# A change to a kernel

A Trainium2 kernel in Tile. Each change is traced through the code before it is run; then its result is given, and at the end why.

## The inputs

From the reference program:

~~~python
D_MODEL = 1024
BATCH = 1
SEQ = 256
DEPTH = 2
CTX_LEN = 256
GRID_W = 64
N_MIXERS = 3
E_BRANCH = 2 * D_MODEL
MLA_HEADS = D_MODEL // 64
MLA_NOPE = 128
MLA_ROPE = 64
MLA_V = 128
MLA_WIDTH = MLA_HEADS * MLA_V
MLA_Q_RANK = D_MODEL // 4
MLA_KV_RANK = D_MODEL // 8
MLA_SPLITS = (MLA_Q_RANK, MLA_Q_RANK + MLA_KV_RANK, MLA_Q_RANK + MLA_KV_RANK + MLA_ROPE)
MLA_IN = MLA_Q_RANK + MLA_KV_RANK + MLA_ROPE + MLA_WIDTH
ROPE_BASE = 10000.0
Q_BLOCK = 128
S5_GROUP = 16
S5_GROUPS = E_BRANCH // S5_GROUP
S5_STATE = 64
S5_CHUNK = 128
DT_MIN = 0.001
DT_MAX = 0.1
CONV_WIDTH = 31
CONV_PAD = CONV_WIDTH // 2
DEEPNORM_ALPHA = (2.0 * DEPTH) ** 0.25
DEEPNORM_BETA = (8.0 * DEPTH) ** -0.25
NORM_EPS = 1e-6
DEPTH_2 = 1
CHUNK = 64
LEFT_CHUNKS = 8
HEAD_DIM = 64
N_HEADS_A = 8
N_HEADS_B = 8
WIDTH_A = N_HEADS_A * HEAD_DIM
WIDTH_B = N_HEADS_B * HEAD_DIM
MAX_REL = 128
N_REL = 2 * MAX_REL + 1
QUERY_BLOCK = 128
D_FF = 2816
CONV_WIDTH_2 = 3
EPS = 1e-6
def setup_inputs(seed=0):
    out = dict(first_inputs(seed))
    for name, value in second_inputs(seed + 1).items():
        if name != "x":
            out[name + "_2"] = value
    return out
def setup_inputs(seed=0):
    import zlib
    import numpy as np
    out = dict(_drawn_inputs(seed))
    spreads = {}
    factors = {'ctx': 8.0,
     'c_ctx': 6.617,
     'b_mod': 8.0,
     'mla_w_in': 2.807,
     'mla_q_norm': 8.0,
     'mla_kv_norm': 8.0,
     'mla_w_uq': 6.922,
     'mla_w_uk': 7.618,
     'mla_w_uv': 2.925,
     'mla_w_out': 3.103,
     's5_w_in': 3.854,
     's5_lam_re': 64.0,
     's5_lam_im': 64.0,
     's5_log_dt': 64.0,
     's5_b_re': 64.0,
     's5_b_im': 64.0,
     's5_c_re': 64.0,
     's5_c_im': 64.0,
     's5_d': 4.21,
     's5_w_glu': 3.796,
     's5_b_glu': 8.0,
     's5_w_out': 3.754,
     'norm1_g_2': 5.758,
     'q_norm_g_2': 8.0,
     'k_norm_g_2': 8.0,
     'rel_bias_2': 3.764,
     'norm2_g_2': 3.782,
     'ffn_conv_b_2': 7.822}
    for name, (base, spread) in spreads.items():
        noise = np.random.default_rng([zlib.crc32(name.encode()), seed]).standard_normal(out[name].shape)
        drawn = base * np.exp(spread * noise) if base else spread * noise
        out[name] = __import__('jax').numpy.asarray(drawn.astype(out[name].dtype))
    for name, factor in factors.items():
        out[name] = (out[name] * factor).astype(out[name].dtype)
    return out
~~~

## The kernel

This version passes the check below. Parts that the changes do not touch are left out, as marked.

~~~python
import math
from contextlib import ExitStack
import numpy as np
import concourse.bass as bass
import concourse.bacc as bacc
import concourse.tile as tile
from concourse import mybir
from concourse.bass_utils import run_bass_kernel_spmd
F32 = mybir.dt.float32
F32R = mybir.dt.float32r
AF = mybir.ActivationFunctionType
ALU = mybir.AluOpType
AX = mybir.AxisListType
PSUM = bass.MemoryType.PSUM
DRAM = bass.MemoryType.DRAM
P = 128
D = 1024
KT = 8
NL = 256
NT = 512
HM = 16
ALPHA = 4.0 ** 0.25
EPS = 1e-6
MLA_SCALE = 192.0 ** -0.5
TWO_PI = 2.0 * math.pi
# ... lines 26 to 29 left out
ROUND = 1.5 * 2.0 ** 23
V_COND, V_BMOD, V_LN, V_NRM, V_QN, V_KVN = 0, 16, 64, 96, 112, 114
V_DSK, V_BGLU, V_QG, V_KG, V_CW, V_CB, V_END = 115, 147, 179, 180, 181, 313, 357
C_ID, C_BLK, C_TRI, C_CAU, C_COS, C_SIN, C_DG, C_END = 0, 128, 256, 384, 512, 768, 1024, 1040
PRE_LATE = 1
SUM_LAST = 2
WARM = (0, 0, 0, 0)
FR = 4
FRT = ("raw", "whi", "wlo", "raw")
FRK = (range(7), range(7, 8))
RAW_TILES = (8, 12, 9, 13, 10, 14, 11, 15)
RAW_TAGS = ("raw", "whi")
RUNS = (4,)
X2A = 4
FILLS = (3, 1, 2, 0, 1, 1, 0, 1, 1, 1, 1)
LNA = True
LNC = 2
NR = 2
TPM = (1, 2, 3, 4)
TOEP = 0
ZGM = 6
PREM = (1, 1, 1, 1, 1, 1, 0, 0)
HLL = False
NAT = (6, 8)
X1L = True
RK = ((0,0,None),(0,0,8),(1,0,None),(1,0,8))
TA = (4, 0, 5, 1, 6, 2, 7, 3)
RQ_AT = 10
ORD = ("p", "d", "s")
KS = (0, 0)
KVP = True
HALVES = ("T0", "B", "B", 0, 1, "F", "B", "B", "X", "R1", 2, 3, "T1")
S5_LATE = 16
LATE_AT = ()
SL1 = 1
SL2 = 1
GREST = 3
KB = 2
FIRST_OUT = 2
GFIRST = 1
GPACE = 12
BOTH = False
UB = True
TZ = 2
S5_EARLY = 10
S5_SPLIT = range(2, 8)
GLU_PLAIN = 3
GLU_EARLY = 6
# ... lines 78 to 80 left out
def _token_order():
    s, c = np.meshgrid(np.arange(4), np.arange(64), indexing="ij")
    return (4 * c + s).reshape(-1)
# ... lines 84 to 104 left out
def _feat(v):
    return np.asarray(v).reshape(-1, P).T
def _tiles(w, mb, ks=8):
    k, m = w.shape
    t = w.reshape(k // (P * ks), ks, P, m // mb, mb)
    return np.ascontiguousarray(t.transpose(3, 0, 2, 1, 4)).reshape(-1, P, ks * mb)
def _layout(a):
# ... lines 112 to 114 left out
    xs = np.concatenate([a["x"][0][tok], a["ctx"][0][tok]], axis=0)
    o["xT"] = np.ascontiguousarray(xs.T.reshape(KT, P, NT).transpose(1, 0, 2))
    o["cst"] = _constants()
    def mod_cols(l, j):
        return a["w_mod"][l][:, j * 512:(j + 1) * 512]
    groups = [[(0, 0), (0, 1), (0, 2), (0, 3)], [(0, 4), (0, 5), (1, 4), (1, 5)], [(1, 0), (1, 1), (1, 2), (1, 3)]]
    wm = np.stack([np.stack([mod_cols(*g[c]) for c in ((0, 2, 1, 3) if i == 0 else range(4))]) for i, g in enumerate(groups)])
    wm = wm.reshape(3, 2, 2, KT, P, 512).transpose(0, 3, 1, 4, 2, 5)
    o["wmod"] = np.ascontiguousarray(wm).reshape(48, P, 1024)
    bm = np.stack([np.stack([a["b_mod"][l][j * 512:(j + 1) * 512] for l, j in g]) for g in groups])
    bm = bm.reshape(3, 4, 4, P).transpose(3, 0, 2, 1).reshape(P, 48)
    cond = np.stack([a["c"][0], a["c_ctx"]]).reshape(2, KT, P).transpose(2, 1, 0).reshape(P, 16)
    ln = np.concatenate([_feat(a["ln_g"][0]), _feat(a["ln_b"][0]), _feat(a["ln_g"][1]), _feat(a["ln_b"][1])], axis=1)
    nrm = np.concatenate([_feat(a["norm1_g_2"][0]), _feat(a["norm2_g_2"][0])], axis=1)
    g64 = lambda v: np.concatenate([v, v]).reshape(P, 1)
    cw = a["ffn_conv_w_2"][0].reshape(3, 2, 22, P).transpose(3, 2, 1, 0).reshape(P, 132)
    cb = a["ffn_conv_b_2"][0].reshape(2, 22, P).transpose(2, 1, 0).reshape(P, 44)
    dsk = np.zeros((4, 32, 32), np.float32)
    dsk[:, :16] = a["s5_d"][0].reshape(32, 4, 16).transpose(1, 2, 0)
    dsk = dsk.reshape(P, 32)
    o["vec"] = np.ascontiguousarray(np.concatenate([
        cond, bm, ln, nrm, _feat(a["mla_q_norm"][0]), _feat(a["mla_kv_norm"][0]), dsk,
        _feat(a["s5_b_glu"][0].reshape(2, 16, P).transpose(1, 0, 2).reshape(-1)),
        g64(a["q_norm_g_2"][0]), g64(a["k_norm_g_2"][0]), cw, cb], axis=1))
    w = a["mla_w_in"][0]
    q, kv, kr, gate = w[:, :256], w[:, 256:384], w[:, 384:448], w[:, 448:]
    o["w_in1"] = _tiles(np.concatenate([kv, q, kr, kr, gate], axis=1), P)
    uq = a["mla_w_uq"][0].reshape(256, HM, 192)
    nope = uq[:, :, :128].transpose(1, 2, 0)
    uk = a["mla_w_uk"][0].transpose(1, 2, 0)
    fold = np.concatenate([nope, uk], axis=2).reshape(HM // 2, 2, P, 384).transpose(0, 2, 1, 3)
    o["w_fold"] = np.ascontiguousarray(fold).reshape(HM // 2, P, 768)
    rope = uq[:, :, 128:].reshape(2, P, 2, 4, 2, 64).transpose(2, 1, 3, 0, 4, 5)
    o["w_rope"] = np.ascontiguousarray(rope).reshape(2, P, 1024)
    uv = a["mla_w_uv"][0].reshape(P, 2, 8, P).transpose(1, 0, 2, 3)
    o["w_uv"] = np.ascontiguousarray(uv).reshape(2, P, 1024)
    o["w_out1"] = _tiles(a["mla_w_out"][0], P)
    st = lambda v: np.ascontiguousarray(v[0].transpose(0, 2, 1)).reshape(P, P)
    o["lam"] = np.ascontiguousarray(np.stack([
        st(a["s5_lam_re"]), st(a["s5_lam_im"]),
        np.broadcast_to(a["s5_log_dt"][0][:, None, :], (2, 64, P)).reshape(P, P)], axis=1))
    bt = lambda v: v[0].transpose(0, 2, 1, 3).reshape(P, 16, 128)
    ct = lambda v: v[0].transpose(0, 3, 1, 2).reshape(P, 16, 128)
    o["bc"] = np.ascontiguousarray(np.stack([
        bt(a["s5_b_re"]), bt(a["s5_b_im"]), ct(a["s5_c_re"]), ct(a["s5_c_im"])], axis=2).transpose(1, 0, 2, 3))
    o["w_u"] = _tiles(a["s5_w_in"][0], P)
    wg = a["s5_w_glu"][0].reshape(2048, 2, 16, P).transpose(0, 2, 1, 3).reshape(2048, 4096)
    o["w_glu"] = _tiles(wg, P)
    o["w_out2"] = _tiles(a["s5_w_out"][0], P)
    w = a["w_in_2"][0]
    sl = lambda j: w[:, 512 * j:512 * (j + 1)]
    o["w_qk"] = _tiles(np.concatenate([sl(0), sl(1), sl(3), sl(4)], axis=1), P)
    o["w_v"] = np.concatenate([_tiles(sl(2), 512, 2), _tiles(sl(5), 512, 2)])
    gg = w[:, 3072:].reshape(D, 2, KT, P).transpose(0, 2, 1, 3).reshape(D, 2048)
    o["w_gate"] = _tiles(gg, P)
    k_q = np.arange(256)[None, :] - 128 - np.arange(P)[:, None]
    idx = np.clip(-k_q, -128, 128) + 128
    o["relb"] = np.ascontiguousarray(a["rel_bias_2"][0][:, idx].transpose(1, 0, 2))
    br = np.stack([_tiles(a["w_branch_a_2"][0], 256, 4), _tiles(a["w_branch_b_2"][0], 256, 4)], axis=1)
    o["w_br"] = np.ascontiguousarray(br).reshape(8, P, 1024)
    o["w_out3"] = _tiles(a["w_out_2"][0], P)
    up = a["w_ffn_up_2"][0].reshape(D, 2, 22, P).transpose(0, 2, 1, 3).reshape(D, 5632)
    o["w_up"] = _tiles(up, P)
    o["w_dn0"] = _tiles(a["w_ffn_down_2"][0][:2048], P)
    o["w_dn1"] = _tiles(a["w_ffn_down_2"][0][2048:], P, 6)
    return o
class Builder:
    def __init__(self, tc, A, out, dbg=None):
        self.tc, self.nc, self.A, self.out = tc, tc.nc, A, out
        self.dbg = dbg or {}
        self.n = 0
    def t(self, pool, shape, dt=F32, tag=None, bufs=None):
        self.n += 1
        name = f"{tag or 'x'}_{self.n}"
        return pool.tile(list(shape), dt, name=name, tag=tag or name, bufs=bufs)
    def ps(self, tag="a", shape=(P, 512), dt=F32):
        return self.t(self.psp, shape, dt, tag, {"a": 4, "b": 2, "c": 2}[tag])
    def dump(self, name, ap):
        if name in self.dbg:
            self.nc.sync.dma_start(out=self.dbg[name], in_=ap)
    def mm(self, out, l, r, start, stop):
        self.last = self.ins(self.nc.tensor.matmul(out, l, r, start=start, stop=stop))
    @staticmethod
    def ins(x):
        return getattr(x, "ins", x)
    def mm3(self, out, l, r, start, stop):
        self.mm(out, l[0], r[0], start, False)
        self.mm(out, l[0], r[1], False, False)
        self.mm(out, l[1], r[0], False, stop)
    def split(self, hi, lo, src):
        self.nc.scalar.copy(hi, src)
        return self.tt(lo, src, hi.bitcast(F32), ALU.subtract)
    def stream(self, src, n):
        nc = self.nc
        raw = self.t(self.wp, [P, n], F32, "raw", 3)
        self.load = self.ins(nc.sync.dma_start(out=raw, in_=src))
        hi = self.t(self.wp, [P, n], F32R, "whi", 3)
        lo = self.t(self.wp, [P, n], F32R, "wlo", 3)
        self.split(hi, lo, raw)
        return hi, lo
    def unit(self, name, i, ks, mb):
        hi, lo = self.stream(self.A[name][i], ks * mb)
        v = lambda x: x.rearrange("p (k m) -> p k m", k=ks)
        return v(hi), v(lo)
    def linear(self, ps, name, i0, nu, ks, x, tok, start=True, stop=True, u0=0):
        for u in range(nu):
            hi, lo = self.unit(name, i0 + u, ks, P)
            for k in range(ks):
                kk = (u0 + u) * ks + k
                self.mm3(ps, (hi[:, k], lo[:, k]), (x[0][:, kk, tok], x[1][:, kk, tok]),
                         start and u == 0 and k == 0, stop and u == nu - 1 and k == ks - 1)
    def linear32(self, ps, name, i, x, tok):
        for _ in self.linears32([ps], name, [i], x, tok):
            pass
    def linears32(self, ps, name, ms, x, tok):
        raw = []
        for i in ms:
            raw.append(self.t(self.wp, [P, KT, P], F32, "raw", 3))
            self.nc.sync.dma_start(out=raw[-1].rearrange("p k m -> p (k m)"), in_=self.A[name][i])
        for k in range(KT):
            for w, p in zip(raw, ps):
                self.mm(p, w[:, k], x[:, k, tok], k == 0, k == KT - 1)
            yield
    def tt(self, out, a, b, op):
        return self.ins(self.nc.vector.tensor_tensor(out, a, b, op=op))
    def rstd(self, out, src, eps):
        if self.cols(out) > NL:
            self.nc.scalar.activation(out, src, AF.Ln, bias=eps)
            self.nc.scalar.activation(out, out, AF.Exp, scale=-0.5)
        else:
            self.nc.scalar.activation(out, src, AF.Sqrt, bias=eps)
            self.nc.vector.reciprocal(out, out)
    @staticmethod
    def cols(ap):
        return math.prod(ap.shape[1:])
    def early_table(self, pool, n, after):
        w = self.t(pool, [P, 1], F32, "warm", 1)
        self.nc.scalar.activation(w, after, AF.Ln if n > NL else AF.Sqrt, scale=0.0, bias=self.eps)
    def run(self):
        tc, nc = self.tc, self.nc
        with ExitStack() as es:
            self.cp = es.enter_context(tc.tile_pool(name="cst", bufs=1))
            self.wp = es.enter_context(tc.tile_pool(name="wts", bufs=3))
            self.big = es.enter_context(tc.tile_pool(name="big", bufs=1))
            self.psp = es.enter_context(tc.tile_pool(name="ps", bufs=1, space=PSUM))
            self.dp = es.enter_context(tc.tile_pool(name="dr", bufs=1, space=DRAM))
            self.consts()
            self.scratch()
            pool = lambda n, side=None: tc.tile_pool(name=n, bufs=1, side=side, reuse_waits="tile")
            with pool("l0") as self.l0:
                rest = self.region1(pool)
                with pool("att") as self.att:
                    self.mla_heads(rest)
            with pool("x1", "right") as xp:
                self.x1 = self.t(xp, [P, KT, NL])
                with pool("o0") as self.tmp:
                    self.mla_out(pool)
                with pool("l1") as self.l1:
                    self.s5()
                with pool("l1b") as self.l1:
                    self.s5_glu()
            with pool("b2") as self.b2:
                self.block2_attn()
            with pool("b3") as self.b3:
                self.block2_ffn()
    def s16(self, shape, dt=F32):
        return self.t(self.big, shape, dt, "s16", 5)
    def consts(self):
        nc, cp = self.nc, self.cp
        self.cst = self.t(cp, [P, C_END])
        self.vec = self.t(cp, [P, V_END])
        nc.sync.dma_start(out=self.vec, in_=self.A["vec"])
        nc.sync.dma_start(out=self.cst, in_=self.A["cst"])
        self.ident = self.cst[:, C_ID:C_ID + P]
        self.ones = {}
        for n in (1024, 256, 128):
            o = self.t(cp, [P, P])
            nc.gpsimd.memset(o, 1.0 / n)
            self.ones[n] = o
        e = self.t(cp, [P, 2])
        nc.gpsimd.memset(e[:, 0:1], EPS)
        nc.gpsimd.memset(e[:, 1:2], EPS / (ALPHA * ALPHA))
        self.eps, self.eps_a = e[:, 0:1], e[:, 1:2]
        self.cond = self.t(cp, [P, KT, 32])
        nc.gpsimd.memset(self.cond, 0.0)
        nc.scalar.activation(self.cond[:, :, 0:2], self.vec[:, 0:16].rearrange("p (k r) -> p k r", r=2), AF.Silu)
    def scratch(self):
        d = lambda shape, n: self.t(self.dp, shape, F32, n)
        self.BTd = d([16, P, 1024], "BTd")
        self.CCd = d([16, P, 1024], "CCd")
        self.Kd = d([P, 16, 112], "Kd")
        self.Td = d([P, 64, 64], "Td")
        self.FEd = d([P, 2304], "FEd")
        self.LAd = d([P, 24, P], "LAd")
        self.sgd = d([16, P, NL], "sgd")
        self.ud = d([P, 16, 4, P], "ud")
        self.yd = d([P, 16, 4, 64], "yd")
    def mod_steps(self, g):
        nc = self.nc
        ps = self.ps("a")
        for k in range(KT):
            for hf in range(2):
                raw = self.t(self.wp, [P, 2, 512], F32, "raw", 3)
                nc.sync.dma_start(out=raw.rearrange("p a b -> p (a b)"), in_=self.A["wmod"][(g * KT + k) * 2 + hf])
                for j in range(2):
                    c = 2 * hf + j
                    self.mm(ps[32 * c:32 * c + 32, :], self.cond[:, k, :], raw[:, j, :], k == 0, k == KT - 1)
            if k < KT - 1:
                yield
        rows = self.t(self.wp, [P, 512], F32, "raw", 3)
        nc.scalar.copy(rows, ps)
        pt = self.ps("c", (P, 4, 4, 32))
        for b in range(4):
            nc.tensor.transpose(pt[:, b].rearrange("p a b -> p (a b)"), rows[:, b * P:(b + 1) * P], self.ident)
        m = self.mods[g]
        bias = self.vec[:, V_BMOD + 16 * g:V_BMOD + 16 * g + 16].rearrange("p (b j) -> p b j", b=4)
        self.tt(m, pt[:, :, :, 0:2], bias.unsqueeze(3).to_broadcast([P, 4, 4, 2]), ALU.add)
        if g == 1:
            nc.vector.tensor_scalar(m, m, 1.0 / ALPHA, None, op0=ALU.mult)
        else:
            nc.vector.tensor_scalar(m[:, :, 2:4], m[:, :, 2:4], 1.0, None, op0=ALU.add)
        yield
    def mod_first(self, hf):
        nc = self.nc
        ps = self.ps("b")
        for k in range(4):
            for part in range(2):
                kk = k + 4 * part
                raw = self.gates[part][:, 2 * k:2 * k + 2]
                nc.sync.dma_start(out=raw.rearrange("p a b -> p (a b)"), in_=self.A["wmod"][2 * kk + hf])
                for j in range(2):
                    c = 2 * part + j
                    self.mm(ps[32 * c:32 * c + 32, :], self.cond[:, kk, :], raw[:, j, :], k == 0, k == 3)
            yield
        rows = self.t(self.wp, [P, 512], F32, "raw", 3)
        nc.scalar.copy(rows, ps)
        pt = self.ps("c", (P, 4, 4, 32))
        for b in range(4):
            nc.tensor.transpose(pt[:, b].rearrange("p a b -> p (a b)"), rows[:, b * P:(b + 1) * P], self.ident)
        m = self.mod0.rearrange("p b (j h) r -> p b j h r", h=2)[:, :, :, hf]
        bias = self.vec[:, V_BMOD:V_BMOD + 16].rearrange("p (b j h) -> p b j h", b=4, h=2)[:, :, :, hf]
        self.tt(m, pt[:, :, 0:2, 0:2], bias.unsqueeze(3).to_broadcast([P, 4, 2, 2]), ALU.add)
        self.tt(m, m, pt[:, :, 2:4, 0:2], ALU.add)
        nc.vector.tensor_scalar(m[:, :, 1], m[:, :, 1], 1.0, None, op0=ALU.add)
        yield
    def region1(self, pool):
        self.mods = [self.t(self.cp, [P, 4, 4, 2]) for _ in range(3)]
        self.mod0, self.modg, self.mod1 = self.mods
        with pool("l0t") as self.l0t, pool("keep") as keep:
            with pool("pre0") as pre:
                FE, L4 = self.s5_factors(keep, pre)
                gates = self.mla_in()
                next(gates)
            with pool("pre1") as pre:
                bg = self.s5_pre(FE, self.pre_tiles(pre), 0, S5_EARLY)
                next(bg)
                next(bg)
                next(bg)
                with self.tc.issue_after(self.first_loads):
                    self.nc.sync.dma_start(out=self.FEd[:, :2048], in_=FE.rearrange("p f r g s -> p (f r g s)"))
                    self.nc.sync.dma_start(out=self.FEd[:, 2048:], in_=L4.rearrange("p r g -> p (r g)"))
                for m in range(HM - GREST):
                    next(gates)
                    if m * (S5_EARLY - 3) // GPACE != (m + 1) * (S5_EARLY - 3) // GPACE:
                        next(bg, None)
                for _ in bg:
                    pass
        return gates
    @staticmethod
    def sh(m, kt, r):
        return m[:, kt % 4, kt // 4, r:r + 1]
    @staticmethod
    def sc(m, kt, r):
        return m[:, kt % 4, 2 + kt // 4, r:r + 1]
    def gt(self, l, kt, r):
        return self.modg[:, kt % 4, 2 * l + kt // 4, r:r + 1]
    def rope(self, pool, out, x, tag, bufs=2):
        nc = self.nc
        cos = self.cst[:, C_COS:C_COS + NL]
        sin = self.cst[:, C_SIN:C_SIN + NL]
        r = self.t(pool, [P, NL], F32, tag, bufs)
        nc.vector.stream_shuffle(r, x, [j + 16 if j < 16 else j - 16 for j in range(32)])
        self.tt(r, r, sin, ALU.mult)
        self.tt(out, x, cos, ALU.mult)
        self.tt(out, out, r, ALU.add)
    def mla_in(self):
        nc, l0 = self.nc, self.l0
        xT = self.s16([P, KT, NT])
        hh = self.s16([P, KT, NT], F32R)
        hl = self.s16([P, KT, NT], F32R)
        h = (hh, hl)
        al = slice(0, NT)
        def ready(hf):
            kts = range(4 * hf, 4 * hf + 4)
            for kt in kts:
                for r in range(2):
                    sl = slice(r * NL, (r + 1) * NL)
                    nc.vector.tensor_scalar(xT[:, kt, sl], xT[:, kt, sl], self.sc(self.mod0, kt, r), self.sh(self.mod0, kt, r),
                                            op0=ALU.mult, op1=ALU.add)
            for kt in kts:
                self.h_last = self.split(hh[:, kt], hl[:, kt], xT[:, kt])
        def load(hf):
            for kt in range(4 * hf, 4 * hf + 4):
                nc.sync.dma_start(out=xT[:, kt], in_=self.A["xT"][:, kt])
        def half(ps, i, hf, plain=False):
            w = self.A["w_in1"][i][:, 512 * hf:512 * hf + 512]
            if plain:
                raw = self.t(self.wp, [P, 512], F32, "raw", 3)
                nc.sync.dma_start(out=raw, in_=w)
            else:
                hi, lo = self.stream(w, 512)
            for k in range(4):
                kk, c = 4 * hf + k, slice(k * P, (k + 1) * P)
                if plain:
                    self.mm(ps, raw[:, c], xT[:, kk], kk == 0, kk == KT - 1)
                else:
                    self.mm3(ps, (hi[:, c], lo[:, c]), (hh[:, kk], hl[:, kk]), kk == 0, kk == KT - 1)
        self.gates = [self.s16([P, 8, NT]) for _ in range(2)]
        first = [self.ps() for _ in range(4)]
        with self.in_order(*ORD):
            fm = [self.mod_first(hf) for hf in range(2)]
            self.keep_busy(self.ones[256], KS[0])
            for _ in range(4):
                next(fm[0])
                self.keep_busy(self.ones[256], KS[1])
            load(0)
            for op in HALVES:
                if op == "T0":
                    next(fm[0])
                    self.tables(0)
                    ready(0)
                elif op == "F":
                    self.tables(1)
                elif op == "B":
                    next(fm[1])
                elif op[:1] == "K" if isinstance(op, str) else False:
                    self.keep_busy(self.ones[256], int(op[1:]))
                elif op == "X":
                    load(1)
                elif op == "R1":
                    next(fm[1])
                elif op == "T1":
                    ready(1)
                else:
                    half(first[op], op, 0, KVP and op == 0)
        mk = lambda shape: (self.t(l0, shape, F32R), self.t(l0, shape, F32R))
        self.ckv = mk([P, NT])
        self.V = mk([P, 4, P])
        self.qn = mk([P, 2, NT])
        self.kr = mk([P, NT])
        tmp = self.t(self.l0t, [P, NT], F32, "ltmp", 5)
        half(first[0], 0, 1, True)
        kv = self.t(self.l0t, [P, NT], F32, "ltmp", 5)
        nc.scalar.copy(kv, first[0])
        nc.scalar.activation(tmp, kv, AF.Square)
        pss = self.ps("b")
        self.mm(pss, self.ones[128], tmp, True, True)
        rs = self.t(self.l0t, [P, NT], F32, "ltmp", 5)
        self.rstd(rs, pss, self.eps)
        nc.vector.scalar_tensor_tensor(kv, kv, self.vec[:, V_KVN:V_KVN + 1], rs, op0=ALU.mult, op1=ALU.mult)
        self.split(self.ckv[0], self.ckv[1], kv)
        pt = self.ps("c", (P, 4, P))
        for j in range(4):
            nc.tensor.transpose(pt[:, j], kv[:, j * P:(j + 1) * P], self.ident)
        self.split(self.V[0], self.V[1], pt)
        qs, pss = [], self.ps("b")
        for j in range(2):
            ps = first[1 + j]
            half(ps, 1 + j, 1)
            q = self.t(self.l0t, [P, NT], F32, "ltmp", 5)
            nc.scalar.copy(q, ps)
            sq = self.t(self.l0t, [P, NT], F32, "ltmp", 5)
            nc.scalar.activation(sq, q, AF.Square)
            self.mm(pss, self.ones[256], sq, j == 0, j == 1)
            qs.append(q)
        rs = self.t(self.l0t, [P, NT], F32, "ltmp", 5)
        self.rstd(rs, pss, self.eps)
        for j in range(2):
            nc.vector.scalar_tensor_tensor(qs[j], qs[j], self.vec[:, V_QN + j:V_QN + j + 1], rs, op0=ALU.mult, op1=ALU.mult)
            self.split(self.qn[0][:, j], self.qn[1][:, j], qs[j])
        self.first_loads = self.load
        ps = first[3]
        half(ps, 3, 1)
        kr = self.t(self.l0t, [P, NT], F32, "ltmp", 5)
        nc.scalar.copy(kr, ps)
        kp = self.t(self.l0t, [P, NT], F32, "ltmp", 5)
        self.rope(self.l0t, kp[:, :NL], kr[:, :NL], "lrope")
        nc.vector.tensor_copy(kp[:, NL:], kr[:, NL:])
        self.split(self.kr[0], self.kr[1], kp)
        yield
        for m in range(HM):
            ps = self.ps()
            self.linear(ps, "w_in1", 4 + m, 1, KT, h, al)
            nc.scalar.activation(self.gates[m // 8][:, m % 8], ps, AF.Silu)
            yield
    def mla_heads(self, rest):
        nc, att = self.nc, self.att
        self.acts = []
        al = slice(0, P)
        lat, cx = slice(0, NL), slice(NL, NT)
        two = lambda x, a, b: (x[0][a, b], x[1][a, b])
        pair = lambda shape, tag, bufs: (self.t(att, shape, F32R, tag + "h", bufs), self.t(att, shape, F32R, tag + "l", bufs))
        st = {}
        def queries(h):
            if h >= HM:
                return
            if h % 8 == 0:
                st["wrope"] = self.unit("w_rope", h // 8, 8, P)
            if h % 2 == 0:
                raw = self.t(self.wp, [P, 2, 384], F32, "raw", 3)
                nc.sync.dma_start(out=raw.rearrange("p a b -> p (a b)"), in_=self.A["w_fold"][h // 2])
                pf = self.ps("a", (P, 2, 2, P))
                for e in range(2):
# ... lines 528 to 533 left out
                for j in range(2):
                    i = (h // 2 % 4) * 2 + j
                    self.mm3(pr, (w[0][:, i], w[1][:, i]), (self.qn[0][:, j], self.qn[1][:, j]), j == 0, j == 1)
                qr = self.t(att, [P, NT], F32, "qr", 1)
                nc.scalar.copy(qr, pr)
                qp32 = self.t(att, [P, NL], F32, "qp", 1)
                self.rope(att, qp32, qr[:, :NL], "arope", 1)
                for e in range(2):
                    st["rot", h + e] = [self.t(att, [P, n], F32R, tag, 3) for n, tag in ((NT, "qf"), (NL, "qq"))]
                    for q, x in zip(st["rot", h + e], (qr, qp32)):
                        own, oth = q[64 * e:64 * e + 64], q[64 - 64 * e:128 - 64 * e]
# ... lines 545 to 554 left out
        def scores(h):
# ... lines 556 to 560 left out
            def rotary(ps, x, q, keys, stop):
                self.mm(ps, x[:, q], self.kr[0][:, keys], False, False)
                self.mm(ps, x[:, q], self.kr[1][:, keys], False, stop)
            for tt in range(2):
# ... lines 565 to 568 left out
                rotary(ps[:, cx], qf, q, cx, True)
                pl.append(self.softmax(att, ps, NT, MLA_SCALE, "pl", 4))
            ps = self.ps("b", (P, 2, NL))
            for tt in range(2):
                q = slice(NL + tt * P, NL + (tt + 1) * P)
                self.mm3(ps[:, tt], two(qa, al, q), two(self.ckv, al, cx), True, False)
                rotary(ps[:, tt], qf, q, cx, True)
            st["p", h] = pl, [self.softmax(att, ps[:, tt], NL, MLA_SCALE, "pc", 4) for tt in range(2)]
        def transposes(h):
            pl, pc = st.pop(("p", h))
# ... lines 579 to 591 left out
        def values(h):
            pt_l, pt_c = st.pop(("pt", h))
            po = self.ps("a")
            for k in range(4):
                self.mm3(po[:, lat], (self.V[0][:, k], self.V[1][:, k]), (pt_l[0][:, k], pt_l[1][:, k]), k == 0, k == 3)
            for k in range(2):
                self.mm3(po[:, cx], (self.V[0][:, 2 + k], self.V[1][:, 2 + k]), (pt_c[0][:, k], pt_c[1][:, k]), k == 0, k == 1)
            o = pair([P, NT], "o", 2)
            self.split(o[0], o[1], po)
            st["o", h] = o
# ... lines 602 to 636 left out
    def softmax(self, pool, ps, n, scale, tag, bufs=2):
        nc = self.nc
        st = self.t(pool, [P, 4], F32, "st", 6)
        p = self.t(pool, [P, n], F32, tag, bufs)
        nc.vector.tensor_reduce(st[:, 0:1], ps, axis=AX.X, op=ALU.max)
        nc.vector.tensor_scalar(st[:, 1:2], st[:, 0:1], -scale, None, op0=ALU.mult)
        nc.scalar.activation(p, ps, AF.Exp, bias=st[:, 1:2], scale=scale, accum_out=st[:, 2:3])
        nc.vector.reciprocal(st[:, 3:4], st[:, 2:3])
        nc.vector.tensor_scalar(p, p, st[:, 3:4], None, op0=ALU.mult)
        return p
# ... lines 647 to 652 left out
        def add(kt, z):
            sq = acc[0] if kt == 0 else self.t(pool, [P, n], F32, tag, bufs)
            nc.scalar.activation(sq, z, AF.Square)
            for i, (p, x) in list(enumerate(((pq, sq), (pm, z))[:1 + mean]))[::-1]:
                if 0 < kt < m:
                    self.tt(acc[i], first[0] if i and kt == 1 else acc[i], x, ALU.add)
                if kt >= m - 1:
                    self.mm(p, self.ones[1024], x if kt >= m else acc[i], kt == m - 1, kt == KT - 1)
            if kt == 0:
                first.append(z)
            if kt == KT - 2:
                self.early_table(pool, n, z[:, 0:1])
        first = []
        return add, pm, pq
    def keep_busy(self, x, n):
        if n:
            ps = self.ps("c", (P, x.shape[1]))
            for _ in range(n):
                self.mm(ps, self.ones[1024], x, True, True)
    def in_order(self, *engines):
        e = mybir.EngineType
        return self.tc.manual_schedule(engines={dict(v=e.DVE, s=e.Activation, g=e.Pool, p=e.PE, d=e.SP)[x] for x in engines})
# ... lines 675 to 705 left out
    def out_first(self):
        self.pp = [self.ps() for _ in range(2)]
        for i in range(2):
            self.linear(self.pp[i], "w_out1", 2 * i, 1, 8, self.acts[0], slice(0, NT), True, False)
    def mla_out(self, pool):
        nc, tmp = self.nc, self.tmp
        z = self.s16([P, KT, NT])
        nc.sync.dma_start(out=z, in_=self.A["xT"])
        al = slice(0, NT)
        FE = self.t(tmp, [P, 2, 2, P, 4])
# ... lines 716 to 722 left out
        GB = self.t(tmp, [P, KT, 4])
# ... lines 724 to 728 left out
        def scaled(kt):
            nc.scalar.activation(zG[:, kt, :NL], z[:, kt, :NL], AF.Copy, scale=G[:, kt, 0:1])
            nc.vector.tensor_scalar(zG[:, kt, NL:], z[:, kt, NL:], G[:, kt, 1:2], None, op0=ALU.mult)
# ... lines 732 to 757 left out
        def each(kt):
            b, c = slice(0, NL), slice(NL, NT)
            nc.scalar.activation(z2[:, kt, c], z[:, kt, c], AF.Identity, scale=G[:, kt, 1:2], bias=Bt[:, kt, 1:2])
            self.h1_last = self.ins(nc.vector.tensor_scalar(
                z2[:, kt, b], z[:, kt, b], G[:, kt, 0:1], Bt[:, kt, 0:1], op0=ALU.mult, op1=ALU.add))
        z2 = self.s16([P, KT, NT])
        ws = [self.t(self.wp, [P, KT, P], F32, "raw", 3) for _ in range(NR)]
        pr = [self.ps() for _ in range(NR)]
        px = self.ps("c", (P, NR, 4))
        for i in range(NR):
            nc.sync.dma_start(out=ws[i].rearrange("p k m -> p (k m)"), in_=self.A["w_u"][i])
        def extra(i):
            for k in range(KT):
                self.mm(px[:, i], ws[i][:, k], GB[:, k], k == 0, k == KT - 1)
        with self.tc.issue_after(self.last):
            for i, k0, k1 in RK:
                if k1 is None:
                    extra(i)
                else:
                    for k in range(k0, k1):
                        self.mm(pr[i], ws[i][:, k], zG[:, k], k == 0, k == KT - 1)
        w = self.t(zg, [P, NR, 4])
# ... lines 780 to 804 left out
    def s5_factors(self, keep, pre):
        nc = self.nc
        FE = self.t(keep, [P, 2, 2, P, 4])
        Fm, Em = FE[:, 0], FE[:, 1]
        lam = self.t(pre, [P, 3, P])
        nc.sync.dma_start(out=lam, in_=self.A["lam"])
        new = lambda: self.t(pre, [P, P], F32, "sp", 14)
        ts = lambda o, i, a, b, p, q: nc.vector.tensor_scalar(o, i, a, b, op0=p, op1=q)
# ... lines 813 to 852 left out
        Q = self.t(pre, [P, 2, 4, P])
# ... lines 854 to 867 left out
        gs = lambda x: x.rearrange("p s g -> p g s")
        def tables(hf):
            for ri in range(2):
                if hf:
                    nc.scalar.copy(Fm[f, ri], gs(Q[f, ri, ::-1]))
                    nc.scalar.copy(Fm[b, ri], gs(Q[b, ri]))
                else:
                    nc.scalar.copy(Em[f, ri], gs(Lp[f, ri]))
                    nc.scalar.copy(Em[b, ri], gs(Lp[b, ri, ::-1]))
            if hf:
                nc.scalar.copy(L4, Lp[:, :, 3])
        L4 = self.t(keep, [P, 2, P])
        self.tables = tables
        return FE, L4
    def cmul(self, pool, o, a, b):
        k, n = b.shape[2], b.shape[3]
        t = [self.t(pool, [P, 2, 3, n], F32, "cm", 2)[:, :, :k] for _ in range(2)]
        for j in range(2):
            x = a[:, j].unsqueeze(1).unsqueeze(1).to_broadcast([P, 2, k, n])
            self.tt(t[j], x, b[:, ::-1] if j else b, ALU.mult)
        self.tt(o[:, 0], t[0][:, 0], t[1][:, 0], ALU.subtract)
        self.tt(o[:, 1], t[0][:, 1], t[1][:, 1], ALU.add)
    def s5_steps(self, pool):
# ... lines 891 to 893 left out
        for l in range(6):
            LA = self.t(pool, [P, 4, P], F32, "LA", 2)
# ... lines 896 to 903 left out
    def pre_tiles(self, pool):
        bufs = dict(bc=2, bt=3, Bp=2, BT=2, sk=2)
        return lambda tag, shape: self.t(pool, shape, F32, tag, bufs.get(tag, 1))
    def late_tiles(self, A, B):
        off, at = dict(FE=(A, 0, 1), Bp=(A, 2048, 1), bt=(A, 3072, 2), zc=(B, 0, 1), Ks=(B, 1792, 1), zb=(B, 2240, 1),
                       bc=(B, 2752, 2), sk=(B, 3776, 2)), {}
        def new(tag, shape):
            if tag in ("BT", "CC"):
                return self.t(self.wp, shape, F32, {"BT": "whi", "CC": "wlo"}[tag], 3)
            T, o, bufs = off[tag]
            n = math.prod(shape[1:])
            i = at[tag] = (at.get(tag, -1) + 1) % bufs
            v = T[:, o + i * n:o + i * n + n]
            names = "abcde"[:len(shape) - 1]
            return v.rearrange("p (%s) -> p %s" % (" ".join(names), " ".join(names)),
                               **{c: d for c, d in zip(names, shape[1:])})
        return new
    def s5_pre(self, FE, new, sb0, sb1):
# ... lines 922 to 928 left out
        for sb in range(sb0, sb1):
# ... lines 930 to 937 left out
            CC = new("CC", [P, 8, 2, 64])
# ... lines 939 to 952 left out
            with self.tc.issue_after(self.first_loads) if sb < 2 else ExitStack():
                (nc.sync if sb < 2 else nc.gpsimd).dma_start(
                    out=self.CCd[sb], in_=CC.rearrange("p g r c -> p (g r c)"))
            BT = new("BT", [P, 4, 2, P])
# ... lines 957 to 989 left out
            if i == n - 1:
                Kv = self.Kd[8 * (sb - i):8 * sb + 8].rearrange("(e j) i c -> j i e c", j=4)
                for j in range(4):
                    nc.scalar.dma_start(out=Kv[j], in_=Ks[32 * j:32 * j + 16, :2 * n])
            yield
    def s5_toeplitz(self, sb0, sb1, part=range(8)):
        Kv = self.Kd.rearrange("(q j) i c -> j i q c", j=2)
        q = slice(4 * sb0, 4 * sb1)
        for j in range(2):
            for s in range(4):
                if 4 * j + s not in part:
                    continue
                r = 64 * j + s
                self.nc.gpsimd.dma_start(out=self.Td[r:r + 61:4, q], in_=Kv[j, :, q, 16 * (3 - s):16 * (3 - s) + 64])
    def s5(self):
# ... lines 1005 to 1037 left out
        def place(m, ps):
            u = self.t(l1, [P, 4, 2, 64], F32, "Ub", 2) if UB else self.t(self.wp, [P, 4, 2, 64], F32, "wlo", 3)
            nc.scalar.copy(u, ps.rearrange("p (r s c) -> p s r c", r=2, s=4))
            nc.scalar.dma_start(out=self.ud[8 * m:8 * m + 8].rearrange("g i s c -> (g i) (s c)"),
                                in_=u.rearrange("p s r c -> p (s r c)"))
            take_back(m)
        def take_back(m):
            U[m] = self.t(l1, [P, 4, 2, 64], F32, "U", 4)
            self.u_read = self.ins(nc.gpsimd.dma_start(out=U[m].rearrange("p q r c -> p q (r c)"),
                                                       in_=udr[:, 4 * m:4 * m + 4]))
        def chunk_sums(m):
# ... lines 1049 to 1057 left out
            S = Sc["x"]
            BT = self.t(self.wp, [P, 4, 2, P], F32, "whi", 3)
            nc.sync.dma_start(out=BT.rearrange("p a b c -> p (a b c)"), in_=self.BTd[m])
            ev = lambda x: x.rearrange("p q r c -> p c r q")
            for q in range(0, 4, 2):
# ... lines 1063 to 1079 left out
            LA = self.t(l1, [P, 24, 16], F32, "LA", 2)
            nc.gpsimd.dma_start(out=LA, in_=self.LAd[:, :, 8 * m - 8:8 * m + 8])
            for l in range(6):
                w, n = 1 << l, 32 >> l
                yield from self.scan_tree(S[:, w - 1::2 * w], S[:, 2 * w - 1::2 * w], LA[:, 4 * l:4 * l + 4], n)
            nc.vector.tensor_copy(Cs[un][:, :, 8 * (m - m0) - 8:8 * (m - m0) + 8], S[:, 63])
        def scan(un):
            prev = Cs[un]
            g0, w = 32 * S5_UNITS[un][0], 32 * len(S5_UNITS[un])
            n = 2048 // w
            for k in range(63):
                cur = Sl[un][k // n][:, k % n]
                yield from self.scan_step(prev, cur, LA0[:, :, g0:g0 + w], w)
                prev = cur
        def direct(m):
# ... lines 1095 to 1097 left out
            Ul = self.t(l1, [P, 4, 64], F32, "Ul", 3)
            nc.sync.dma_start(out=Ul, in_=udr[:, 4 * m:4 * m + 4, 0:64])
            T = Tz[m % TZ]
            k = self.t(l1, [P, 4, 64], F32, "Ysb", 2)
            nc.sync.dma_start(out=k, in_=self.Td[:, 4 * m:4 * m + 4])
            for j in range(2):
                rw = slice(64 * j, 64 * j + 64)
# ... lines 1105 to 1108 left out
        def outputs(m):
            un = unit[m // 4]
            C, S, m0 = Cs[un], Sl[un], 4 * S5_UNITS[un][0]
            CC = self.t(self.wp, [P, 8, 2, 64], F32, "wlo", 3)
            nc.sync.dma_start(out=CC.rearrange("p a b c -> p (a b c)"), in_=self.CCd[m])
            H = self.t(self.wp, [P, 2, 8, 64], F32, "whi", 3)
            g = slice(8 * (m - m0), 8 * (m - m0) + 8)
# ... lines 1116 to 1131 left out
            if m % 2:
                Y = self.t(l1, [P, 8, 64], F32, "Yb", 2)
                nc.scalar.copy(Y, py.rearrange("p m q c -> p (m q) c"))
                nc.scalar.dma_start(out=ydw[:, 4 * m - 4:4 * m + 4], in_=Y)
        def gate(m):
            ps = self.ps("b", (P, NL))
            self.linear32(ps, "w_u", 16 + m, self.h1, lat)
            sg = self.t(l1, [P, NL], F32, "sg", 2)
            nc.scalar.activation(sg, ps, AF.Silu)
            nc.scalar.dma_start(out=self.sgd[m], in_=sg)
        def activate(b):
            if b == 0:
                self.y = self.s16([P, 16, NL], F32R), self.s16([P, 16, NL], F32R)
            y = y32[:, 4 * b:4 * b + 4]
            nc.gpsimd.dma_start(out=y, in_=self.yd[32 * b:32 * b + 32].rearrange("(i g) o t c -> (g o) i (t c)", i=4))
            nc.scalar.activation(y, y, AF.Gelu_apprx_tanh)
            with self.tc.issue_after(self.step_last):
                for i in range(4):
                    self.split(self.y[0][:, 4 * b + i], self.y[1][:, 4 * b + i], y[:, i])
        def glu(m, k0=0, k1=KT, after=None):
            if k0 == 0:
                self.pp.append(self.ps("a" if m < 4 else "b", (P, 2, NL)))
            pp = self.pp[m]
            if m < GLU_PLAIN:
                if k0 == 0:
                    self.raws = [self.t(self.wp, [P, KT, P], F32, "raw", 3) for _ in range(2)]
                    for e in range(2):
                        nc.sync.dma_start(out=self.raws[e].rearrange("p k m -> p (k m)"), in_=self.A["w_glu"][4 * m + 2 * e])
                with self.tc.issue_after(done[after]) if after is not None else ExitStack():
                    for k in range(k0, k1):
                        for e in range(2):
                            self.mm(pp[:, e], self.raws[e][:, k], y32[:, k], k == 0 and e == 0, False)
            else:
                for e in range(2):
                    self.linear(pp[:, e], "w_glu", 4 * m + 2 * e, 1, 8, self.y, lat, e == 0, False)
        def sums(m0, m1):
            for m in range(m0, m1):
# ... lines 1169 to 1176 left out
                if S5_LATE == 16 and m in TPM:
                    with self.tc.issue_after(self.u_read):
                        i = TPM.index(m)
                        n = 8 // len(TPM)
                        self.s5_toeplitz(0, 16, range(n * i, n * i + n))
                yield from chunk_sums(m)
        def take(it, n=1):
            for _ in range(n):
                next(it, None)
        def turns(parts):
            for k in range(3 * max([n for _, n in parts], default=0)):
                for blk, n in parts:
                    if k < 3 * n:
                        take(s[blk])
                        yield
        unit = {b: un for un, bs in enumerate(S5_UNITS) for b in bs}
        s = [scan(un) for un in range(len(S5_UNITS))]
        late = [self.s16([P, 4096]) for _ in range(3)]
        bg = iter(())
        if S5_LATE < 16:
            new = self.late_tiles(*late[1:])
            FE = new("FE", [P, 2, 2, P, 4])
# ... lines 1199 to 1225 left out
    def scan_tree(self, a, d, lam, n):
        t = self.t(self.l1, [P, 32, 2, 2, 16], F32, "sc", 1)[:, :n]
        for x in range(2):
            self.tt(t[:, :, x], lam[:, 2 * x:2 * x + 2].unsqueeze(1).to_broadcast([P, n, 2, 16]),
                    a[:, :, x].unsqueeze(2).to_broadcast([P, n, 2, 16]), ALU.mult)
            yield
        for i in range(2):
            self.tt(d, d, t[:, :, i], ALU.add)
            yield
    def scan_step(self, a, d, lam, w):
        t = self.t(self.l1, [P, 2, 2, w], F32, f"ss{w}", 2)
        self.tt(t, lam.rearrange("p (x r) g -> p x r g", x=2), a.unsqueeze(2).to_broadcast([P, 2, 2, w]), ALU.mult)
        yield
        for i in range(2):
            self.step_last = self.tt(d, d, t[:, i], ALU.add)
            yield
    def s5_glu(self):
        nc, l1 = self.nc, self.l1
# ... lines 1244 to 1248 left out
        for m in range(16):
# ... lines 1250 to 1261 left out
            sg = self.t(l1, [P, NL], F32, "sg", 3)
            nc.sync.dma_start(out=sg, in_=self.sgd[m])
            self.tt(s, s, sg, ALU.mult)
            self.split(gh[:, m], gl[:, m], s)
        z = self.x1
        self.raw = self.s16([P, KT, NL + 2])
        G = self.raw[:, :, NL:]
# ... lines 1269 to 1284 left out
    def norms(self, z, add, pm, pq):
        nc, l1 = self.nc, self.l1
        nat = lambda x: x.rearrange("p (c s) -> p s c", s=4)
        own = lambda x: x.rearrange("p (s c) -> p s c", s=4)
        self.raws = []
        products = [self.raw_product(j, tag) for j, tag in zip(RAW_TILES, RAW_TAGS * 4)]
        stage = [self.t(self.wp, [P, 2, NL + 2], F32, "wlo", 3) for _ in range(2)]
        def run(n):
            for _ in range(n):
                while products and next(products[0], self) is self:
                    products.pop(0)
        def keep(k):
            o = stage[k // 2][:, k % 2]
            nc.scalar.copy(o, self.raws[k])
            self.raws[k] = o
        rs = self.t(l1, [P, NL], F32, "rs", 1)
        mu = self.t(l1, [P, NL], F32, "mu", 1)
        st = self.t(self.wp, [P, 4, NL], F32, "wlo", 3)
        self.stat = [st[:, i] for i in range(3)]
        S, M, R = self.stat
# ... lines 1305 to 1358 left out
    def raw_product(self, j, tag):
        ps = self.ps("a", (P, NL + 2))
        raw = self.t(self.wp, [P, KT, P], F32, tag, 3)
        self.nc.sync.dma_start(out=raw.rearrange("p k m -> p (k m)"), in_=self.A["w_qk"][j])
        self.raws.append(ps)
        for k in range(KT):
            self.mm(ps, raw[:, k], self.raw[:, k], k == 0, k == KT - 1)
            yield
    def rms(self, pool, x, j):
        nc = self.nc
# ... lines 1369 to 1385 left out
    def block2_attn(self):
# ... lines 1387 to 1407 left out
        V = lambda tt, ab, m: (vh[:, tt, ab, 128 * m:128 * m + 128], vl[:, tt, ab, 128 * m:128 * m + 128])
        def raw_done(k):
            j, ps = RAW_TILES[k], self.raws[k]
            x = self.t(b2, [P, NL], F32, "as", 3)
            w = ps[:, NL:]
# ... lines 1413 to 1423 left out
        def stick_scores(h):
            rw, m = rows(h), h // 2
            ps = self.ps("b", (P, 384))
            self.mm3(ps[:, 0:256], two(qk, 12 + m, rw, s0), two(qk, 8 + m, rw, lat), True, False)
            self.mm(ps[:, 0:128], tri[:, 2], neg, False, True)
            self.mm3(ps[:, c1], two(qk, 12 + m, rw, s1), two(qk, 8 + m, rw, s1), True, False)
            self.mm(ps[:, c1], tri[:, 2], neg, False, True)
            nc.scalar.copy(zb[:, h], ps)
            nc.scalar.activation(sp[:, h], zb[:, h], AF.Abs)
            self.exp_last = self.ins(nc.scalar.activation(sp[:, h], sp[:, h], AF.Exp, scale=-1.0))
# ... lines 1434 to 1462 left out
        def norms():
            self.rstd(rqk, rqk, self.eps)
            for m in range(4):
                nc.vector.scalar_tensor_tensor(ka[:, m], ka[:, m], gn, rk[:, m], op0=ALU.mult, op1=ALU.mult)
                self.split(qh[:, 4 + m], ql[:, 4 + m], ka[:, m])
        def gate(m):
            ps = self.ps("a", (P, NL))
            self.linear(ps, "w_gate", m, 1, KT, hn, lat)
            nc.scalar.activation(gp[m // 8][:, m % 8], ps, AF.Tanh, scale=0.5)
        def mix(ab, h, w):
            rw, m = rows(h), h // 2
            po = self.ps("a", (P, NL))
            self.mm3(po, V(0, ab, m), (w[0][:, 0:256], w[1][:, 0:256]), True, False)
            self.mm3(po[:, s1], V(1, ab, m), (w[0][:, c1], w[1][:, c1]), False, True)
            self.split(oh[rw, ab, m], ol[rw, ab, m], po[rw])
        def stick(h):
# ... lines 1479 to 1481 left out
            self.split(sh, sl, s)
            yield
            pc = self.ps("c", (P, 384))
            self.mm(pc[:, 0:256], tri[:, 0], sh[:, 0:256], True, False)
# ... lines 1486 to 1493 left out
            self.split(w[0], w[1], z)
            yield
            mix(1, h, w)
            yield
        def relative(h):
            rw, m = rows(h), h // 2
            bias = self.t(b2, [P, NL], F32, "bias", 3)
            nc.sync.dma_start(out=bias, in_=self.A["relb"][:, h])
            nc.gpsimd.memset(bias[0:64, 192:256], -1e30)
            ps = self.ps("b", (P, 384))
# ... lines 1504 to 1514 left out
            for i, c in parts:
                nc.scalar.activation(s[:, c], s[:, c], AF.Exp, bias=st[:, 0, i:i + 1], accum_out=st[:, 1, i:i + 1])
            yield
            nc.vector.reciprocal(st[:, 2], st[:, 1])
            for i, c in parts:
# ... lines 1520 to 1524 left out
            self.split(t[0], t[1], pt)
            yield
            mix(0, h, t)
            yield
        def heads(fn, fill):
            hs = [fn(h) for h in range(8)]
            for i in range(10):
                for h in (i, i - 1, i - 2):
                    if 0 <= h < 8:
                        next(hs[h])
                fill(i)
# ... lines 1536 to 1554 left out
        def more(n):
            for f in fill[:n]:
                f()
            del fill[:n]
# ... lines 1559 to 1564 left out
        def gates(i):
            for m in range(4 + 12 * i // 10, 4 + 12 * (i + 1) // 10):
                gate(m)
# ... lines 1568 to 1570 left out
        for mm in range(4):
            W = [self.unit("w_br", 2 * mm + ab, 4, 256) for ab in range(2)]
# ... lines 1573 to 1594 left out
    def block2_ffn(self):
# ... lines 1596 to 1598 left out
        first = [self.ps("a", (P, NL)) for _ in range(FR)]
        raws = []
        for j in range(FR):
            raws.append(self.t(self.wp, [P, KT, P], F32, FRT[j], 3))
            nc.sync.dma_start(out=raws[-1].rearrange("p k m -> p (k m)"), in_=self.A["w_up"][j])
        for ks in FRK:
            for j in range(FR):
                for k in ks:
                    self.mm(first[j], raws[j][:, k], self.xg[:, k], k == 0, k == KT - 1)
        hn, rs = self.rms(b3, x, 1)
        ah = self.t(b3, [P, 22, NL], F32R)
# ... lines 1610 to 1629 left out
        for m in range(KT):
# ... lines 1631 to 1634 left out
            self.tt(o, ps, x[:, m], ALU.add)
            nc.sync.dma_start(out=self.out[m * P:(m + 1) * P], in_=o)
def _build(arrays, dbg=()):
    nc = bacc.Bacc("TRN2", target_bir_lowering=False, num_devices=1)
    A = {k: nc.dram_tensor(f"in_{k}", v.shape, F32, kind="ExternalInput").ap() for k, v in arrays.items()}
    out = nc.dram_tensor("out_x", (D, NL), F32, kind="ExternalOutput").ap()
    dv = {k: nc.dram_tensor(f"dbg_{k}", s, F32, kind="ExternalOutput").ap() for k, s in dict(dbg).items()}
    with tile.TileContext(nc, schedule_with_timeline_sim=True) as tc:
        Builder(tc, A, out, dv).run()
    return nc
def kernel(**inputs):
    arrays = _layout({k: v for k, v in inputs.items() if not k.startswith("cv_")})
    nc = _build(arrays)
    r = run_bass_kernel_spmd(nc, [{f"in_{k}": v for k, v in arrays.items()}], core_ids=[0])
    got = r.results[0]["out_x"]
    return np.ascontiguousarray(got.T).reshape(1, NL, D)
~~~

## The check

Each version is built for the chip and then run in the instruction-level simulator with its race detector on. The run must end, and the outputs must be finite and agree with the reference within bounds. A version can fail by a data race, a semaphore race, a deadlock, NaN or inf, wrong values, a read of memory that it has not written, or a refusal by the build. The simulator fills memory that was never written with NaN and refuses most reads of bytes that still belong to an earlier tile. Tile gives a tile its slot at its first write; tiles of one tag take their slots in the order in which the code first writes them, while other ready work may be reordered; a deadlock over slots is found when the kernel is built.

## Change 1, to the kernel above

~~~diff
--- before.py
+++ after.py
@@ -312,14 +312,18 @@
     def mod_steps(self, g):
         nc = self.nc
         ps = self.ps("a")
-        for k in range(KT):
-            for hf in range(2):
-                raw = self.t(self.wp, [P, 2, 512], F32, "raw", 3)
-                nc.sync.dma_start(out=raw.rearrange("p a b -> p (a b)"), in_=self.A["wmod"][(g * KT + k) * 2 + hf])
-                for j in range(2):
-                    c = 2 * hf + j
-                    self.mm(ps[32 * c:32 * c + 32, :], self.cond[:, k, :], raw[:, j, :], k == 0, k == KT - 1)
-            if k < KT - 1:
+        for k0 in range(0, KT, 2):
+            raws = {}
+            for k in range(k0, k0 + 2):
+                for hf in range(2):
+                    raws[k, hf] = raw = (self.t(self.wp, [P, 2, 512], F32, "raw", 3) if (k, hf) != (k0 + 1, 1) else
+                                         self.t(self.att, [P, 2, 512], F32, "mw", 1))
+                    nc.sync.dma_start(out=raw.rearrange("p a b -> p (a b)"), in_=self.A["wmod"][(g * KT + k) * 2 + hf])
+            for k in range(k0, k0 + 2):
+                for c in range(4):
+                    self.mm(ps[32 * c:32 * c + 32, :], self.cond[:, k, :], raws[k, c // 2][:, c % 2, :], k == 0, k == KT - 1)
+            yield
+            if k0 < KT - 2:
                 yield
         rows = self.t(self.wp, [P, 512], F32, "raw", 3)
         nc.scalar.copy(rows, ps)
~~~

### Trace

1. The diff has one hunk, in `mod_steps(g)`.
 - The loop `for k in range(KT)` becomes `for k0 in range(0, KT, 2)` with a dictionary `raws` keyed by `(k, hf)`.
 - Loads: of the four tiles of a pair, three come from `self.wp` tag "raw" (3 slots, 4096 bytes per partition each). The fourth, `(k0 + 1, 1)`, comes from `self.att`, new tag "mw" (1 slot, 4096 bytes).
 - Matmuls: they move behind all four loads, loop over `c in range(4)` and read `raws[k, c // 2][:, c % 2, :]`. The PSUM tile `ps` (tag "a") and its four 32-partition strips stay the same.
 - Yields: one after every pair, plus one more when `k0 < KT - 2`.
 - No semaphore is written by hand.

2. Which tile gets the extra slot? At k0 = 0 the comparison is with (1, 1), so (0,0), (0,1) and (1,0) take "raw" and (1,1) takes "mw". At k0 = 4, (4,0), (4,1), (5,0) are "raw" and (5,1) is "mw". At k0 = 6, (7,1) is "mw". The chained assignment `raws[k, hf] = raw = (...)` stores the same object under the key and under the name used by the DMA. Every key read later, `raws[k, 0]` and `raws[k, 1]` for both k, has therefore been filled in that pair.

3. Do the loads bring the right rows? The source index is still `(g * KT + k) * 2 + hf`. For g = 1, k0 = 0: 16, 17, 18, 19. Middle pair k0 = 4: 24 to 27. Last pair: 28 to 31. For g = 2 the end is (16 + 7) * 2 + 1 = 47, inside the 48 blocks of `o["wmod"]`. Each block is [P, 1024], and the "mw" tile rearranges to [P, 1024] too. The whole tile is written, so no byte is read unwritten.

4. Does the strip mapping change? Formerly `c = 2 * hf + j` read `raw[:, j, :]`. Now c = 0, 1, 2, 3 read (hf 0, j 0), (hf 0, j 1), (hf 1, j 0), (hf 1, j 1). It is the same mapping, and the PE order within one k is unchanged. The operands are float32 in SBUF, stationary [P, 32], moving [P, 512], output [32, 512] in one bank. All are legal as before, since the pool of the moving tile does not alter its kind.

5. Could the start flags now clear another strip's sum? Start is set at k == 0 for each c, stop at k == 7. In the first pair all four k = 0 matmuls precede the k = 1 ones. The Trainium skill (PSUM page) states that `first_mm` clears the bank's bits over the 32-partition quadrants written. Strip c is exactly quadrant c, so each start touches only its own strip. After k = 0 no start is issued, and `ps` accumulates eight products per strip. This closes.

6. Do the callers' turn counts still hold? Old code: k = 0..6 yield seven times, then k = 7, `rows`, the transposes and the final yield share the eighth turn. New code: k0 = 0, 2, 4 yield twice each, six; k0 = 6 yields once, seven; the final yield is the eighth. The eighth turn holds `rows`, the transposes and the writes to `m`. A caller that takes eight turns still gets `self.mods[g]` filled. The second yield of a pair is an empty turn.

7. Can the three "raw" slots lock up? In one turn the code first-writes three "raw" tiles and one "mw" tile, then reads all four. Running it: the three DMAs wait for the three previous "raw" tiles, and those are released by readers traced earlier. The k0 matmuls need the first two tiles. The k0 + 1 matmuls need the third and "mw". No fourth "raw" is requested before the matmuls are traced, because the fourth tile is in "mw". The next "raw" request, `rows` or another user, waits on these matmuls, which wait only on their DMAs and earlier work. `mw` at k0 = 2 waits for the k = 1 matmuls with c = 2, 3 of the pair before. No cycle appears.

8. Could a different user hold a "raw" slot across this turn, so that three are never free? The printed users are `stream`, whose raw is consumed by `split` at once; the `rest` generator, which loads through `linear` and yields after its matmuls; and the `w_fold` raw in `queries`, made and consumed within one function as far as printed. `queries` contains no printed yield. `linears32` does hold "raw" over yields, but its printed users lie in `s5`, after `att`. The helpers in `mla_heads` are partly left out, so this closes for the printed lines only.

9. Is the DMA into a reused slot ordered with the previous readers? The tiles come from pools, and accesses are tracked per tile, so the DMA into "mw" waits for its old matmuls. The first "mw" tile may lie on bytes of the closed `pre0`, `pre1`, `l0t` or `keep` pools. `att` is opened with the same `pool` lambda as those, with `reuse_waits="tile"`, and the scheduler generates the waits against the old tiles. The DMA writes 4096 bytes, all inside the new tile.

10. Does `self.att` exist when the generator runs? It is set by `with pool("att") as self.att`, and `self.mla_heads(rest)` runs inside. The first group is handled by `mod_first`; the g = 1 values feed `gt`, and `mla_out` follows after `att` closes. The calls of `mod_steps` are in left-out lines. No printed line calls it outside, in `region1`, `mla_in` or printed `mla_out`. A call in `s5` or later would take a tile from a closed pool, but no printed line shows one.

11. Space: 4096 more bytes in `att`. Long-lived printed pools: 80 KiB `s16`, 36 KiB `wts`, 20 KiB `l0`, about 8.5 KiB constants, near 144.5 KiB of about 208 KiB. `att` has near 63 KiB. Its printed tags ("qr", "qp", "arope", "qf", "qq", "o", "pl", "pc", "st") take some 33 KiB. The transposed probabilities and folded queries have left-out buffer counts, so the total cannot be formed. This is the chief open risk.

12. Is `rows` affected? It takes one "raw" slot in the eighth turn, after the k = 6 and 7 matmuls, and `nc.scalar.copy(rows, ps)` reads a finished `ps`. The copy depends on all the matmuls through `ps`, so it waits for the last one.

13. Weighing: the values, flags, turns and slots all come out the same or closed. The riskiest new access is the fourth tile in "mw". It is closed by its pool tag with one slot and by the matmuls traced in the same turn, which leave exactly three "raw" tiles held. What remains possible is a refusal for `att` space, or a left-out call outside `att`. The forecast is that the version will pass.

Verdict before the run: it passes the check (chance of passing: 80 in 100).

### Result

The version passed the check.

## Why change 1 passed

A near version deadlocked:

~~~text
DeadlockException: Deadlock detected!
Tile mw_478_2294 (needed by I-2295, InstDMACopy from kernel.py::321) is waiting for a slot of tag 'mw' of pool 'att' (bufs=1); all of that tag's slots are held by mw_407_1990.
Tile raw_432_2106 (needed by I-2107, InstDMACopy from kernel.py::210) is waiting for a slot of tag 'raw' of pool 'wts' (bufs=3); all of that tag's slots are held by raw_404_1984, raw_405_1986, raw_406_1988.
Tile ptlh_490_2351 (needed by I-2360, InstTensorCopy from kernel.py::205) is waiting for a slot of tag 'ptlh' of pool 'att' (bufs=1); all of that tag's slots are held by ptlh_449_2184.
[cut]
~~~

From that version to this one:

~~~diff
--- before.py
+++ after.py
@@ -320,8 +320,8 @@
                                          self.t(self.att, [P, 2, 512], F32, "mw", 1))
                     nc.sync.dma_start(out=raw.rearrange("p a b -> p (a b)"), in_=self.A["wmod"][(g * KT + k) * 2 + hf])
-            yield
             for k in range(k0, k0 + 2):
                 for c in range(4):
                     self.mm(ps[32 * c:32 * c + 32, :], self.cond[:, k, :], raws[k, c // 2][:, c % 2, :], k == 0, k == KT - 1)
+            yield
             if k0 < KT - 2:
                 yield
~~~

A pair of `k` needs four tiles of 4096 bytes per partition, and tag "raw" has three slots. Two things are to be seen here; the second keeps this safe. The condition `(k, hf) != (k0 + 1, 1)` sends the fourth tile to "mw". No `yield` stands between the four loads and the matmuls that read them, so no other code can ask for a "raw" slot while this pair's readers are still untraced.

The near version had `yield` before the matmul loop. Its message shows `raw_404_1984`, `raw_405_1986` and `raw_406_1988` holding all three slots and `mw_407_1990` holding "mw". `raw_432_2106`, requested by code that ran during the yield, waits for a slot. Likely its reader, or work that depends on it, stands ahead of the held tiles' matmuls in the PE order; the cut message does not print that edge. `mw_478_2294` and `ptlh_490_2351` wait further along.

Two rules decide it. The stated check says that tiles of one tag are first written in code order, and Tile frees a slot only after all accesses to the tile that holds it. With `yield` after the matmuls, the readers are traced before any later request, and they wait only for their own loads and earlier work.

The values stay the same: source index, strip and `k == 0` start are unchanged, and each strip is one quadrant.

On a chip. No chip run of this version is shown, and a pass in the simulator leaves that open.

The trace in hindsight. The forecast was right. Step 7 decided it: "No fourth "raw" is requested before the matmuls are traced". The near version's message bears out its count of three "raw" tiles and one "mw".

Step 8 is false in its list, "The printed users are `stream`; the `rest` generator", `w_fold` and `linears32`. Printed code also takes "raw" in `half`, both `rows` tiles, `ws` in `mla_out`, `glu`, `raw_product` and `block2_ffn`; `raw_product` too holds it over yields, though after `att` closes.

The pass settles the space doubt of step 11 and the call-site doubt of step 10. Steps 8, 10 and 11 leaned on left-out lines. The turn count of step 6 recounts to eight in both versions.

To carry over. When a generator's loads are batched, count the slots each tag holds at every `yield`, and check that the readers of a tag's full set of slots are traced before any interleaved code can request that tag.
